# A change to a kernel

A Trainium2 kernel in Tile. Each change is traced through the code before it is run; then its result is given, and at the end why.

## The inputs

From the reference program:

~~~python
D_MODEL = 1024
BATCH = 1
SEQ = 2048
DEPTH = 1
CHUNK = 64
N_META = 16
D_MIX = D_MODEL
HEAD_DIM = 64
LRU_WIDTH = D_MIX // 4
LRU_HEADS = LRU_WIDTH // HEAD_DIM
CONV_A = 4
LRU_C = 8.0
FOX_WIDTH = D_MIX // 2
FOX_HEADS = FOX_WIDTH // HEAD_DIM
Q_BLOCK = 128
RWKV_WIDTH = D_MIX - LRU_WIDTH - FOX_WIDTH
RWKV_HEADS = RWKV_WIDTH // HEAD_DIM
W_RANK = 64
A_RANK = 64
G_RANK = 128
V_RANK = 32
GN_EPS = 64e-5
A_COLS = 2 * LRU_WIDTH
B_COLS = 3 * FOX_WIDTH + FOX_HEADS
C_COLS = 3 * RWKV_WIDTH + W_RANK + A_RANK + G_RANK
D_IN = A_COLS + B_COLS + C_COLS
C_SPLITS = (RWKV_WIDTH, 2 * RWKV_WIDTH, 3 * RWKV_WIDTH, 3 * RWKV_WIDTH + W_RANK, 3 * RWKV_WIDTH + W_RANK + A_RANK)
D_FF = 2816
CONV_F = 3
EPS = 1e-6
kernel_name = "hybrid_lru_fox_rwkv7_stream_block"
~~~

The reference program's inputs, by name, type and shape:

~~~text
x: float32 [1, 2048, 1024]
meta_tokens: float32 [16, 1024]
norm_mix_pre: float32 [1, 1024]
norm_mix_post: float32 [1, 1024]
norm_ffn_pre: float32 [1, 1024]
norm_ffn_post: float32 [1, 1024]
w_in: float32 [1, 1024, 3080]
w_out: float32 [1, 1024, 1024]
lru_conv_w: float32 [1, 4, 256]
lru_conv_b: float32 [1, 256]
lru_gate_a_w: float32 [1, 4, 64, 64]
lru_gate_a_b: float32 [1, 256]
lru_gate_x_w: float32 [1, 4, 64, 64]
lru_gate_x_b: float32 [1, 256]
lru_lambda: float32 [1, 256]
fox_f_bias: float32 [1, 8]
rwkv_mu: float32 [1, 1024]
rwkv_w0: float32 [1, 256]
rwkv_w_up: float32 [1, 64, 256]
rwkv_a0: float32 [1, 256]
rwkv_a_up: float32 [1, 64, 256]
rwkv_g_up: float32 [1, 128, 256]
rwkv_v0: float32 [0, 256]
rwkv_v_down: float32 [0, 256, 32]
rwkv_v_up: float32 [0, 32, 256]
rwkv_k_k: float32 [1, 256]
rwkv_k_a: float32 [1, 256]
rwkv_r_k: float32 [1, 4, 64]
rwkv_ln_w: float32 [1, 256]
rwkv_ln_b: float32 [1, 256]
ffn_up: float32 [1, 1024, 5632]
ffn_conv: float32 [1, 3, 5632]
ffn_down: float32 [1, 2816, 1024]
~~~

## The kernel

This version passes the check below. Parts that the changes do not touch are left out, as marked.

~~~python
from contextlib import ExitStack, nullcontext
import concourse.bass as bass
import concourse.tile as tile
from concourse import mybir
from concourse.masks import make_identity
from concourse._compat import with_exitstack
F32 = mybir.dt.float32
F32R = mybir.dt.float32r
BF16 = mybir.dt.bfloat16
I32 = mybir.dt.int32
AF = mybir.ActivationFunctionType
ALU = mybir.AluOpType
AX = mybir.AxisListType
PSUM = bass.MemoryType.PSUM
DRAM = bass.MemoryType.DRAM
P = 128
D = 1024
KD = D // P
META = 16
SEQ = 2048
# ... lines 21 to 26 left out
NFF = FF // P
# ... lines 28 to 31 left out
        self.ctx = ctx
# ... lines 33 to 39 left out
    def n(self, s):
        self.uid += 1
        return f"{s}_{self.uid}"
# ... lines 43 to 57 left out
    for _ in range(3):
# ... lines 59 to 61 left out
def rstd_from(nc, v, ss, width, apart=False):
    stt = nc.vector.scalar_tensor_tensor
    ms, hx, y, t = (v[:, i : i + 1] for i in range(4))
# ... lines 65 to 67 left out
    for _ in range(3):
# ... lines 69 to 72 left out
        stt(t, y, hx, y, op0=ALU.mult, op1=ALU.mult)
# ... lines 74 to 79 left out
    nc.scalar.activation(y, sums[0], AF.Sqrt, scale=1.0 / width, bias=ms)
    nc.vector.reciprocal(y, y)
    return y
def rstd_of(core, v, src, width, junk):
    ss = v[:, 4:5]
    if core.root:
        half = width // 2
        sums = ss, v[:, 5:6]
# ... lines 88 to 91 left out
    core.nc.scalar.activation(junk, src, AF.Square, accum_out=ss)
    return rstd_from(core.nc, v, ss, width, core.apart)
def norm_transpose(core, pools, psum, src, rows, gain, pieces):
# ... lines 95 to 97 left out
    junk = pools["st"].tile([P, D], BF16, tag="stv", name=core.n("xj"), bufs=1)
# ... lines 99 to 102 left out
def transpose_split(core, psum, xt, rows, pieces):
    nc = core.nc
    for k0 in range(0, KD, 4):
# ... lines 106 to 110 left out
        ks = slice(k0, k0 + 4)
# ... lines 112 to 120 left out
def load_parts(core, raws, src, hi, lo):
    pool, tag, bufs = raws
    raw = pool.tile(list(hi.shape), F32, tag=tag, name=core.n("raw"), bufs=bufs)
    core.loaded = core.nc.sync.dma_start(raw[:], src)
    core.nc.scalar.activation(hi, raw[:], AF.Copy)
    core.nc.vector.tensor_tensor(lo, raw[:], hi, op=ALU.subtract)
def mm3(nc, out, ah, al, bh, bl, first, last, more=False):
# ... lines 128 to 131 left out
    tiles = [(0, META)] + [(META + P * i, P) for i in range(SEQ // P)]
    cuts = ((0, 4, 7), (7, 10, 13), (13, 15, 17))[part]
    return [tiles[a:e] for a, e in zip(cuts, cuts[1:])]
def w_in_norm(core, pools, psum, x, meta, gain, part):
    blocks = []
    for b, tl in enumerate(w_in_tokens(part)):
        t0 = tl[0][0]
# ... lines 139 to 142 left out
    for t0, n, tl, hi, lo in blocks:
        for s, rows in tl:
            src = meta if s < META else x[s - META : s - META + rows, :]
# ... lines 146 to 149 left out
def w_in_weights(core, pools, w_in, c0, scr, part):
    if part == 0:
        src = w_in[:, c0 : c0 + P].rearrange("(k p) c -> p k c", p=P)
        pair = split_load(core, pools["w"], (pools["nt"], "nt_x", None), src, [P, KD, P], "w")
    else:
        pair = [pools["w"].tile([P, KD, P], F32R, tag=s, name=core.n(s)) for s in ("wh", "wl")]
    for t, kept in zip(pair, w_in_kept(scr, c0)):
        t = t[:].rearrange("p k c -> p (k c)").bitcast(F32)
        core.loaded = core.nc.sync.dma_start(*((kept, t) if part == 0 else (t, kept)))
    return pair
def w_in_step(core, pools, psum, weights, block, kind, c0, scr):
# ... lines 161 to 163 left out
    t0, n, tl, hi, lo = block
# ... lines 165 to 183 left out
    def turn():
        r0 = c0 - 1536
        pt = psum.tile([P, 4, P], F32, tag="mm", name=core.n("psv"))
        for i, (s, rows) in enumerate(tl):
# ... lines 188 to 216 left out
    for t0, n, tl, hi, lo in blocks:
# ... lines 218 to 227 left out
def w_in_part(core, pools, psum, w_in, blocks, scr, part):
# ... lines 229 to 231 left out
    waiting = [None]
    def step(*args):
        after = w_in_step(core, pools, psum, *args, scr)
        if waiting[0]:
            waiting[0]()
        waiting[0] = after
# ... lines 238 to 242 left out
    last = [(w_in_weights(core, pools, w_in, c0, scr, part), kind, c0) for kind, c0 in units[-2:]]
# ... lines 244 to 247 left out
def scratch(tc, ctx, core):
    dr = ctx.enter_context(tc.tile_pool(name="scr", bufs=1, space=DRAM))
    scr = {
# ... lines 251 to 260 left out
        "part": dr.tile([SEQ, D], F32, name="scr_part"),
# ... lines 262 to 267 left out
        scr[s] = dr.tile([512, T], F32, name="scr_" + s)
# ... lines 269 to 277 left out
    core.future = c.tile([META, META], F32, name="future")
    core.futureb, core.identb = (c.tile([P, P], BF16, name=s) for s in ("futureb", "identb"))
# ... lines 280 to 285 left out
    core.ones_row = c.tile([1, P], F32, name="ones_row")
    nc.vector.memset(core.ones_row[:], 1.0)
    core.ccol = c.tile([P, NKT, NH], F32, name="ccol")
    nc.vector.memset(core.ccol[:], 0.0)
    core.cref = c.tile([P, NKT, NH], F32, name="cref")
    core.ncref = c.tile([1, NKT, NH], F32, name="ncref")
    core.ctail = c.tile([NH, META], F32, name="ctail")
    nc.vector.memset(core.ctail[:], 0.0)
    core.ones_col = c.tile([P, 1], F32R, name="ones_col")
    nc.vector.memset(core.ones_col[:].bitcast(F32), 1.0)
    core.ones_64 = c.tile([META, 64], F32, name="ones_64")
    nc.vector.memset(core.ones_64[:], 1.0)
    core.ones_8 = c.tile([NH, 1], F32, name="ones_8")
    nc.vector.memset(core.ones_8[:], 1.0)
def gate_block(core, R, f_bias, scr, tl):
    nc = core.nc
    t0, n = tl[0][0], sum(r for _, r in tl)
    if t0 == 0:
        core.fb = core.const.tile([NH, 1], F32, name="fb")
# ... lines 305 to 347 left out
class Attn:
    ONES = 1
    def __init__(self, core, pool, psum, more, scr):
        self.core, self.pool, self.psum, self.more, self.scr = core, pool, psum, more, scr
# ... lines 352 to 354 left out
        self.pending, self.loads, self.steps, self.beside = None, [], [], iter(())
# ... lines 356 to 391 left out
    def keys(self, h, nt):
        nc, scr = self.nc, self.scr
        n = META + P * (nt - 1)
        r = slice(64 * h, 64 * h + 64)
        if n <= KHALF:
            i, half = divmod(self.place, 2)
# ... lines 398 to 415 left out
    def maxima(self, h, b, keys):
        nc, core, scr = self.nc, self.core, self.scr
        k1, k2, v1 = keys
        r = slice(64 * h, 64 * h + 64)
        t0, n, ref = META + 512 * b, 512, 4 * b
# ... lines 421 to 432 left out
        for i, (qo, rows, prior) in enumerate(qt):
            for ci in range(len(MAX_CUTS) - 1):
# ... lines 435 to 437 left out
                ps, last = self.mx(), e == prior + rows
# ... lines 439 to 465 left out
        nc, core, scr = self.nc, self.core, self.scr
        tt = nc.vector.tensor_tensor
# ... lines 468 to 474 left out
        for t, r0, src in ((k2, 0, "kh"), (q3, 0, "qh"), (k1, 0, "kh"), (k1, 64, "kl"), (q1, 0, "qh"), (q1, 64, "qh"), (q2, 0, "ql")):
# ... lines 476 to 526 left out
    def weights(self, h, b, keys, queries, fill):
        nc, core, scr = self.nc, self.core, self.scr
        k1, k2, v1 = keys
        q1, q2, bias = queries
        t0, n = META + 512 * b, 512
# ... lines 532 to 537 left out
        sums, done = {}, 0
        def group_scores(group):
            nonlocal done
            out = []
            for jj in range(0, len(group), 2):
# ... lines 543 to 546 left out
                for j, rows, c0, mw, mo in group[jj : jj + 2]:
                    w, ks = n - c0, P * j
# ... lines 549 to 554 left out
                    last = nc.scalar.activation(p[:rows, :w], ps[:rows, :w], AF.Exp, bias=bias[:rows, j : j + 1])
                    if mw:
                        last = nc.gpsimd.affine_select(
# ... lines 558 to 562 left out
        def group_values(group, ps_, start, end):
            if start:
                sums["po"] = self.psum.tile([P, 512], F32, tag="pv", name=core.n("po"), bufs=1)
                sums["acc"] = self.t([P, 512], "acc")
            po, acc = sums["po"], sums["acc"]
            for i, ((p, _), (j, rows, c0, mw, mo)) in enumerate(zip(ps_, group)):
                at = 64 * (i % 2)
# ... lines 570 to 594 left out
        def ending(po, acc):
# ... lines 596 to 605 left out
            rb = []
# ... lines 607 to 653 left out
        for half, bs in enumerate(((0, 1), (2, 3))):
# ... lines 655 to 671 left out
        for _ in self.beside:
            pass
        for _, _, f in self.later:
            f()
def columns(core, pool, psum, vecs, name, out=None):
# ... lines 677 to 680 left out
    at = 0
    rows = pool.tile([P, P], F32, tag="colrows", name=core.n("rows"))
    todo = list(vecs)
    done = 0
    while todo:
# ... lines 686 to 691 left out
        if at == P or not todo:
# ... lines 693 to 696 left out
            at = 0
# ... lines 698 to 703 left out
CH = 64
# ... lines 705 to 782 left out
class Rwkv:
# ... lines 784 to 789 left out
        self.core, self.pool, self.dpool, self.psum, self.epsum = core, pool, dpool, psum, epsum
        self.scr, self.k = scr, k
# ... lines 792 to 796 left out
        return self.psum.tile([P, 512], F32, tag="at", name=self.core.n("rps"), bufs=2)
# ... lines 798 to 811 left out
    def block(self, b):
# ... lines 813 to 817 left out
        tt = nc.vector.tensor_tensor
        stt = nc.vector.scalar_tensor_tensor
        flat = lambda t: t.rearrange("p c t -> p (c t)")
        half = lambda t, p: t[:, p * nch : (p + 1) * nch]
# ... lines 822 to 833 left out
        for rows, s, out in ((slice(0, 64), "w0_h", sig), (slice(64, 128), "a0_h", av)):
# ... lines 835 to 854 left out
        tt(sig, cs, sig, op=ALU.subtract)
# ... lines 856 to 889 left out
    def chunks(self, b, nch, sg, rav, bk, wc, bon):
        nc, k, core = self.nc, self.k, self.core
        tt = nc.vector.tensor_tensor
# ... lines 893 to 914 left out
        parts = 2 if nblk == 64 else 1
# ... lines 916 to 936 left out
        np_ = nblk * parts
        ix = self.t([P, 256], "ix")
        x3 = ix[:np_, : 16 * jw].rearrange("p (j s) -> p j s", s=16)
        nc.vector.tensor_copy(ix[:np_, : 16 * jw], k["unit"][parts][:np_, :])
        nc.vector.memset(ia[:np_, 0:256:17], 1.0)
        a3 = ia[:np_].rearrange("p (s t) -> p t s", t=16)
        tmp = self.t([P, 256], "itmp")
        for t in range(1, 16):
            m3 = tmp[:np_, : jw * (t + 1)].rearrange("p (j s) -> p j s", s=t + 1)
            nc.gpsimd.tensor_tensor(m3, x3[:, :, : t + 1], a3[:, t : t + 1, : t + 1].to_broadcast([np_, jw, t + 1]), op=ALU.mult)
            nc.vector.tensor_reduce(x3[:, :, t : t + 1], m3, axis=AX.X, op=ALU.add)
        dxv = dx[:ni].rearrange("i q (u j) s -> u (i q) (j s)", u=parts)
        for q in range(parts):
# ... lines 950 to 1034 left out
        gain = self.ps().rearrange("p (c a t) -> p c a t", a=2, t=64)
        for c in range(nch):
            for h in range(2):
                for p in range(2):
                    j = 2 * (p * nch + c) + h
                    nc.tensor.matmul(
                        gain[64 * h : 64 * h + 64, c, p], sc[:, j, 0:64], w3[:, j, 0:64],
                        start=c == 0 and p == 0, stop=False, skip_group_check=True,
                    )
        for c in range(nch):
            for h in range(2):
                hs = slice(64 * h, 64 * h + 64)
                for p in range(2):
                    nc.tensor.matmul(
                        gain[hs, c, p], gt[hs, p * nch + c], st[hs, c, p], start=False, stop=True,
                        skip_group_check=True,
                    )
            nc.vector.tensor_copy(st[:, c + 1], gain[:, c])
# ... lines 1053 to 1055 left out
        R_ = min(P, CH * nch)
# ... lines 1057 to 1060 left out
        on = og[:R_, 0:4].rearrange("p j t -> p (j t)")[:, : 256 * ntl].rearrange("p (q a t) -> p q a t", a=2, t=P)
        fo = og[:, 8:12].rearrange("p j t -> p (j t)")[:, : 2 * CH * nch].rearrange("p (a t) -> p a t", a=2)
        sm = self.t([P, 4, ntl * 2, 2], "gsm")
        mean, ss, r1, t0 = (sm[:R_, i] for i in range(4))
        v4 = lambda t: t.rearrange("p q a h t -> p (q a) h t")
        for h in range(2):
# ... lines 1067 to 1088 left out
            tt(v4(od)[:, :, h], pv, mh.to_broadcast([R_, 2 * ntl, 64]), op=ALU.subtract)
# ... lines 1090 to 1092 left out
        rsqrt(nc, r1, ss, t0)
# ... lines 1094 to 1098 left out
        for p in range(2):
# ... lines 1100 to 1108 left out
            nc.scalar.activation(
                fo[:, p], ps[:, :n], AF.Identity,
                scale=k["ln_w"][:, p : p + 1], bias=k["ln_b"][:, p : p + 1],
            )
            tt(fo[:, p], fo[:, p], bon[:, p * nch : (p + 1) * nch].rearrange("p c t -> p (c t)"), op=ALU.add)
            tt(fo[:, p], fo[:, p], pg[:, :n], op=ALU.mult)
        t0 = self.start(b) + a
        nc.sync.dma_start(
            self.scr["mix"][768:1024, t0 : t0 + n - a].rearrange("(p r) t -> r p t", r=P), fo[:, :, a:n]
        )
        yield
def lru_consts(core, pool, psum, w):
# ... lines 1121 to 1137 left out
    e, s, s2, acc, t, pos = (v[:, i] for i in range(6))
# ... lines 1139 to 1143 left out
    nc.vector.tensor_tensor(s2, s, s, op=ALU.mult)
    nc.vector.memset(acc, 1.0 / 17)
    for d in (15, 13, 11, 9, 7, 5, 3, 1):
        nc.vector.tensor_tensor(acc, acc, s2, op=ALU.mult)
# ... lines 1148 to 1159 left out
def lru_block(core, R, scr, k, b):
    nc = core.nc
    t0 = max(0, Rwkv.start(b))
    n = min(T, Rwkv.start(b + 1)) - t0
    c0 = PAD + t0
    tt = nc.vector.tensor_tensor
# ... lines 1166 to 1168 left out
    def raw(row, a):
        t = R.t([P, 260], "lraw", bufs=2)[:, : c0 + n - a]
        nc.sync.dma_start(t, scr["p"][row : row + P, a : c0 + n])
        return t
    for p in range(2):
# ... lines 1174 to 1193 left out
        tt(u, al, al, op=ALU.mult)
# ... lines 1195 to 1203 left out
        tt(y, y, ya, op=ALU.mult)
# ... lines 1205 to 1207 left out
        nc.sync.dma_start(scr["mix"][P * p : P * p + P, t0 : t0 + n], u)
        yield
class Banks:
    def __init__(self, core, pools):
        self.core, self.pools, self.wide, self.turn = core, pools, False, -1
    def next(self):
        if not self.wide:
            pool, tag, n = self.pools[-2]
        else:
            self.turn += 1
            ring = [p for p in self.pools for _ in range(p[2])]
            pool, tag, n = ring[self.turn % len(ring)]
        return pool.tile([P, 512], F32, tag=tag, name=self.core.n("pswo"), bufs=n)
def w_out_split(core, pool, w_out, scr):
    for k in range(KD):
        hi, lo = (pool.tile([P, D], F32R, tag="nt_x", name=core.n("wo")) for _ in range(2))
        load_parts(core, (pool, "nt_x", None), w_out[k * P : (k + 1) * P, :], hi[:], lo[:])
        for i, t in enumerate((hi, lo)):
            core.nc.sync.dma_start(scr["wo"][k, i], t[:].bitcast(F32))
        yield
def w_out_load(core, pool, scr):
    nc = core.nc
    wh = pool.tile([P, KD, D], F32R, tag="woh", name="woh", bufs=1)
    wl = pool.tile([P, KD, D], F32R, tag="wol", name="wol", bufs=1)
    for k in range(KD):
        for i, t in enumerate((wh, wl)):
            nc.sync.dma_start(t[:, k].bitcast(F32), scr["wo"][k, i])
    return wh, wl
def w_out_tile(core, pool, psum, scr, w, x, meta, gain, s, rows, v):
# ... lines 1237 to 1241 left out
    load_parts(core, (pool, "wr", 1), mixed, mh[:, :, :rows], ml[:, :, :rows])
    xt = pool.tile([P, D], F32, tag="wx", name=core.n("wx"))
    nc.sync.dma_start(xt[:rows], meta[s : s + rows, :] if s < META else x[s - META : s - META + rows, :])
    halves = []
    for c in range(2):
# ... lines 1247 to 1250 left out
        halves.append(ps)
    junk = [mh[:, 4 * c : 4 * c + 4].rearrange("p k t -> p (k t)") for c in range(2)]
    add_normed(core, pool, halves, rows, gain, xt, junk)
    nc.sync.dma_start(scr["h"][s : s + rows, :], xt[:rows])
    return xt, rstd_of(core, v[:rows], xt[:rows], D, mh[:rows].rearrange("p k t -> p (k t)"))
def add_normed(core, pool, halves, rows, gain, x, junk):
    nc = core.nc
    v = pool.tile([P, 8], F32, tag="rs2", name=core.n("rs2"))
    s0, s1 = v[:rows, 4:5], v[:rows, 5:6]
    for c, acc in ((0, s0), (1, s1)):
        nc.scalar.activation(junk[c][:rows], halves[c][:rows], AF.Square, accum_out=acc)
    if core.root:
        r1 = rstd_root(core, v[:rows], (s0, s1), D)
    else:
        nc.vector.tensor_tensor(s0, s0, s1, op=ALU.add)
        r1 = rstd_from(nc, v[:rows], s0, D, core.apart)
    for c in range(2):
        cs = slice(512 * c, 512 * c + 512)
        y = halves[c][:rows]
        nc.vector.scalar_tensor_tensor(y, y, r1, gain[:rows, cs], op0=ALU.mult, op1=ALU.mult)
        nc.vector.tensor_tensor(x[:rows, cs], x[:rows, cs], y, op=ALU.add)
def add_scaled(core, pool, halves, gain, x, junk):
    nc = core.nc
    v = pool.tile([P, 8], F32, tag="rs2", name=core.n("rs2"))
    sums = v[:, 4:5], v[:, 5:6]
    for y, acc in zip(halves, sums):
        nc.scalar.activation(junk, y, AF.Square, accum_out=acc)
    for c, y in enumerate(halves):
        nc.vector.tensor_tensor(y, y, gain[:, 512 * c : 512 * c + 512], op=ALU.mult)
    r1 = rstd_root(core, v, sums, D)
    for c, y in enumerate(halves):
        xc = x[:, 512 * c : 512 * c + 512]
        nc.vector.scalar_tensor_tensor(xc, y, r1, xc, op0=ALU.mult, op1=ALU.add)
HALO = 2
FFN_TILES = [(0, HALO)] + [(HALO + P * i, P) for i in range(SEQ // P)]
FBLK = 342
# ... lines 1287 to 1289 left out
PRODUCTS = {
    "p1": ("g0", "a0", "x"), "p5": ("s1", "t1", "y"), "p6": ("s2", "t2", "x"), "p3": ("s4", "b1", "y"),
    "p7": ("s3", "t3", "x"), "p2": ("g1", "a1", "z"), "p4": ("v1", "t4", "x"),
}
OPERANDS = list(PRODUCTS.values())
def ffn_norm(core, pool, psum, scr, s, rows, rs, gain, quarters, sup):
    nc = core.nc
    xt = pool.tile([P, D], F32, tag="nt_x", name=core.n("xt"))
    t0 = s + META - HALO
    nc.sync.dma_start(xt[:rows], scr["h"][t0 : t0 + rows, :])
    nc.vector.scalar_tensor_tensor(xt[:rows], xt[:rows], rs[:rows], gain[:rows], op0=ALU.mult, op1=ALU.mult)
    for half in range(2):
        ps = psum.tile([P, 4, P], F32, tag="mm", name=core.n("pst"))
        for k in range(HK):
            k0 = P * (HK * half + k)
            nc.tensor.transpose(ps[:, k, :rows], xt[:rows, k0 : k0 + P], core.ident[:rows, :rows])
        for i, blk in enumerate("ab"):
            b0 = FBLK * (2 * sup + i)
            a, e = max(s, b0), min(s + rows, b0 + FN)
            if a < e:
                core.evac(quarters[f"{blk}{half}"][:, :, a - b0 : e - b0], ps[:, :, a - s : e - s])
QUARTERS = ("a0", "a1", "b0", "b1", "t1", "t2", "t4")
def ffn_quarters(core, pool, sup):
    t = pool.tile([P, len(QUARTERS), HK, FN], F32, tag="q", name=core.n("q"))
    q = {s: t[:, i] for i, s in enumerate(QUARTERS)}
    used = SEQ + HALO - FBLK * (2 * sup + 1)
    if used < FN:
        for s in ("b0", "b1"):
            core.nc.gpsimd.memset(q[s][:, :, used:], 0.0)
    return q
def ffn_sums(core, q, after=nullcontext):
    q["t3"] = q["b0"]
    for k in range(HK):
        for o, x, y in (("t1", "b0", "a0"), ("t2", "b1", "t1"), ("t3", "b1", "b0"), ("t4", "a1", "t2")):
            with after():
                core.nc.gpsimd.tensor_tensor(q[o][:, k], q[x][:, k], q[y][:, k], op=ALU.subtract)
            yield
def split(core, hi, lo, src, eng=None):
    core.nc.scalar.activation(hi, src, AF.Copy)
    (eng or core.nc.vector).tensor_tensor(lo, src, hi, op=ALU.subtract)
def ffn_operand(core, pools, q, i):
    core.slot = (getattr(core, "slot", -1) + 1) % len(pools)
    t = pools[core.slot].tile([P, 2, HK, FN], F32R, tag="xo", name=core.n("xo"))
    split(core, t[:, 0], t[:, 1], q[OPERANDS[i][1]])
    return t
SUMS = ("s2", "s4", "s3", "s1")
def up_sums(core, pool, w_up, scr, js):
    nc = core.nc
    tt = nc.gpsimd.tensor_tensor
    n = HK // 2
    for j, z in ((j, n * i) for j in js for i in range(2)):
# ... lines 1341 to 1345 left out
        tt(v1, v0, v1, op=ALU.add)
        for o, x, y in ((v0, g0, v0), (g0, v1, g0), (g1, g1, g0)):
            tt(o, x, y, op=ALU.subtract)
# ... lines 1349 to 1351 left out
def down_sums(core, raws, w_down, scr, after):
    nc = core.nc
    for k in range(DOWN_PAIRS):
        l0, r0, l1, r1 = q = [raws.tile([P, 512], F32, tag="uq", name=core.n("ds")) for _ in range(4)]
        for i, t in enumerate(q):
            at = P * (2 * k + i // 2)
            nc.sync.dma_start(t[:], w_down[at : at + P, 512 * (i % 2) : 512 * (i % 2) + 512])
        for i, (o, x, y) in enumerate(((l0, r0, l0), (r0, r1, r0), (r1, r1, l0), (l1, l1, r1))):
            with after():
                nc.gpsimd.tensor_tensor(o[:], x[:], y[:], op=ALU.subtract)
            yield
        for i, t in enumerate(q):
            nc.sync.dma_start(scr["ds"][k, :, 512 * i : 512 * i + 512], t[:])
SUM_OF = {"s1": ("v0", "v1", ALU.add), "s2": ("s1", "g0", ALU.subtract), "s4": ("g1", "s2", ALU.subtract),
          "s3": ("g0", "v0", ALU.subtract)}
class UpWeights:
    def __init__(self, core, raws, ring, w_up, scr, j, sup):
        self.core, self.raws, self.ring, self.w_up, self.scr, self.j = core, raws, ring, w_up, scr, j
        self.own = sup == 0 and j not in EARLY
        self.raw = {s: self.load(s) for s in ("g0", "v0", "v1", "g1")} if self.own else {}
    def new(self):
        return self.raws.tile([P, HK, P], F32, tag="uq", name=self.core.n("uq"))
    def load(self, s):
        raw, j = self.new(), self.j
        if s in SUMS:
            src = self.kept(s)
        else:
            r0, c0 = 512 * int(s[1]), FF * (s[0] == "v") + P * j
            src = self.w_up[r0 : r0 + 512, c0 : c0 + P].rearrange("(k p) c -> p k c", p=P)
        self.core.nc.sync.dma_start(raw[:], src)
# ... lines 1382 to 1385 left out
    def operand(self, i):
        core, s = self.core, OPERANDS[i][0]
        if not self.own:
            raw = self.load(s)
        elif s in SUMS:
            x, y, op = SUM_OF[s]
            raw = self.raw[s] = self.raw["v0"] if s == "s3" else self.new()
            core.nc.gpsimd.tensor_tensor(raw[:], self.raw[x][:], self.raw[y][:], op=op)
            core.nc.sync.dma_start(self.kept(s), raw[:])
        else:
            raw = self.raw[s]
        self.ring.append(self.ring.pop(0))
        t = self.ring[-1].tile([P, 2, HK, P], F32R, tag="uw", name=core.n("uw"))
        split(core, t[:, 0], t[:, 1], raw[:], core.nc.gpsimd if i in POOLED[self.own] else None)
# ... lines 1400 to 1411 stand in the diff
    nc = core.nc
    tt, stt = nc.vector.tensor_tensor, nc.vector.scalar_tensor_tensor
    turn = 1
    units = [(sup, j) for sup in range(SUPERS) for j in range(NFF)]
    ahead = UpWeights(core, raws, ring, w_up, scr, 0, 0)
    ws = [ahead.operand(i) for i in range(7)]
    xs = [tokens(0, i) for i in range(7)]
    def conv(src, u, j, n):
        y = pool.tile([P, FBLK], F32, tag="uy", name=core.n("uy"), bufs=UY)
        cc = u * NFF + j
        core.taken = nc.scalar.activation(y[:, :n], src[:, 2 : n + 2], AF.Copy, scale=cw[:, 88 + cc : 89 + cc])
        for i in (1, 0):
            core.conved = stt(
                y[:, :n], src[:, i : n + i], cw[:, 44 * i + cc : 44 * i + cc + 1], y[:, :n], op0=ALU.mult, op1=ALU.add
# ... lines 1426 to 1429 left out
    def ending(g, v, j, b0, n):
        core.pooled = nc.gpsimd.tensor_tensor(v[:, :n], g[:, :n], v[:, :n], op=ALU.mult)
        nc.sync.dma_start(scr["ff"][P * j : P * j + P, b0 : b0 + n], v[:, :n])
    for at, (sup, j) in enumerate(units):
        b0 = [FBLK * (2 * sup + i) for i in range(2)]
        n = [min(FBLK, SEQ - b) for b in b0]
        s = lambda tag: pool.tile([P, FN], F32, tag=tag, name=core.n(tag), bufs=1 if tag == "u2" else 2)[:]
        between(sup, j)
        more = at + 1 < len(units)
        if more:
            ahead = UpWeights(core, raws, ring, w_up, scr, *units[at + 1][::-1])
        ws_next, bank = [], {}
        turn ^= 1
        for i, (name, (_, _, at_)) in enumerate(PRODUCTS.items()):
            w, x = ws[i], xs[i]
            first = at_ not in bank
            if first:
                bank[at_] = banks[turn].tile([P, 512], F32, tag="up", name=core.n("psu"))[:, :FN]
            ps = bank[at_]
            for k in range(HK):
                mm3(nc, ps, w[:, 0, k], w[:, 1, k], x[:, 0, k], x[:, 1, k], first and k == 0, k == HK - 1, not first)
            if j == NFF - 1 and more:
                xs[i] = tokens(sup + 1, i)
            if more:
                ws_next.append(ahead.operand(i))
# ... lines 1455 to 1463 left out
            elif name == "p3":
# ... lines 1465 to 1470 left out
            elif name == "p2":
# ... lines 1472 to 1474 left out
                ending(gb, vb, j, b0[1], n[1])
            else:
                src = ps
                if not more:
                    src = s("ga")
                    nc.scalar.activation(src, ps, AF.Copy)
                va = conv(src, 1, j, n[0])
                ending(ga, va, j, b0[0], n[0])
        ws = ws_next
DOWN_PRODUCTS = {
    "p1": ("a0", "l0"), "p5": ("s1", "t1"), "p7": ("s3", "t3"), "p6": ("s2", "t2"), "p2": ("a1", "l1"),
    "p3": ("s4", "r1"), "p4": ("b1", "t4"),
}
DOWN_SIDE = ("a0", "b1", "a1", "s1", "s2", "s3", "s4")
DOWN_PAIRS = NFF // 2 - 1
DOWN_CUT = DOWN_PAIRS // 2
def down_visits(pairs):
    for half in range(2):
        for pair in range(pairs):
            first = DOWN_CUT * pair // pairs + DOWN_CUT * half
            yield half, pair, range(first, first + DOWN_CUT)
DOWN_SUMS = ("t1", "t3", "t4", "t2")
DOWN_POOLED = (2, 5)
def down_operands(core, raw, slot, w_down, scr, k, some=range(len(DOWN_PRODUCTS))):
    out, of = [], list(DOWN_PRODUCTS.values())
    for i in some:
        s, t = of[i][1], raw()
        if s in DOWN_SUMS:
            a = 512 * DOWN_SUMS.index(s)
            src = scr["ds"][k, :, a : a + 512]
        else:
            r0, c0 = P * (2 * k + int(s[1])), 512 * (s[0] == "r")
            src = w_down[r0 : r0 + P, c0 : c0 + 512]
        core.nc.sync.dma_start(t, src)
        hl = slot()
        split(core, hl[:, 0], hl[:, 1], t, core.nc.gpsimd if i in DOWN_POOLED else None)
        out.append(hl)
    return out
class Down:
# ... lines 1514 to 1543 stand in the diff
                mm3(nc, ps[name][:], *side[s], wk[:, 0], wk[:, 1], k == ks[0], last)
        if rest:
            ps["rb"] = self.bank()
            rest, side = rest(), self.side(DOWN_PAIRS, pair)
            for name, s, c in (("p2", "a", 0), ("p3", "a", 512), ("p4", "b", 0), ("rb", "b", 512)):
                for i in range(2):
                    wh, wl = (rest[i][:, j, c : c + 512] for j in range(2))
                    mm3(nc, ps[name][:], *side[f"{s}{i}"], wh, wl, name == "rb" and i == 0, i == 1)
        la, rb, lb, u2, ra = (
            pool.tile([P, 512], F32, tag=s, name=core.n(s))[:]
            for pool, s in zip(self.epool, ("la", "rb", "lb", "u2", "ra"))
        )
        tt = nc.vector.tensor_tensor
        core.copied = nc.scalar.activation(la, ps["p1"][:], AF.Copy)
        nc.scalar.activation(rb, ps["p5"][:], AF.Copy)
        nc.scalar.activation(lb, ps["p7"][:], AF.Copy)
        tt(u2, la, ps["p6"][:], op=ALU.add)
        tt(ra, u2, rb, op=ALU.add)
# ... lines 1562 to 1592 stand in the diff
LATE = 8
HELD = 7, 8
class Beside:
    def __init__(self, pace):
        self.pace, self.due, self.gens = pace, 0.0, []
    def add(self, gen):
        self.gens.append(gen)
    def step(self):
        while self.gens:
            try:
                next(self.gens[0])
                return True
            except StopIteration:
                self.gens.pop(0)
        return False
    def advance(self):
        self.due += self.pace if self.gens else 0.0
        while self.due >= 1.0:
            self.due -= 1.0
            if not self.step():
                break
    def finish(self):
        while self.step():
            pass
def recurrences(core, R, lk, f_bias, scr, blocks, part):
# ... lines 1618 to 1620 left out
    for b in ((0, 1, 2), (3, 4, 5), (6, 7, 8))[part]:
        gen = R.block(b)
        while next(gen) != R.SOLVED:
# ... lines 1624 to 1627 left out
_INS = [
# ... lines 1629 to 1631 left out
    "rwkv_r_k", "rwkv_ln_w", "rwkv_ln_b", "ffn_up", "ffn_conv", "ffn_down",
]
_OUTS = [((1, SEQ, D), "float32")]
@with_exitstack
def hybrid_block_kernel(ctx: ExitStack, tc: tile.TileContext, args, out):
    a = {s: v[0] if s != "meta_tokens" else v for s, v in args.items()}
    nc = tc.nc
    core = Core(tc, ctx)
    scr = scratch(tc, ctx, core)
# ... lines 1641 to 1643 left out
    def run(gen):
        for _ in gen:
            pass
    def pool(es, name, bufs, **kw):
        return es.enter_context(tc.tile_pool(name=name, bufs=bufs, **kw))
    right = {"side": "right"}
    early = {"reuse_waits": "tile"}
    def spread(pl, vec, name):
        t = pl.tile([P, D], F32, tag=name, name=name)
        nc.sync.dma_start(t[:], vec.rearrange("(o n) -> o n", o=1).broadcast_to([P, D]))
# ... lines 1654 to 1656 left out
    with ExitStack() as p1:
        core.const = pool(p1, "const1", 1)
# ... lines 1659 to 1664 left out
        with ExitStack() as p1a:
# ... lines 1666 to 1668 left out
            sums = up_sums(core, pool(p1a, "us", 1), a["ffn_up"], scr, EARLY)
            split_out = w_out_split(core, pools["nt"], a["w_out"], scr)
            following = w_in_norm(core, pools, ps_mm, x, meta, g_pre, 0)
            for part in range(3):
                blocks = following
                if part == 0:
# ... lines 1675 to 1678 left out
                units = w_in_part(core, pools, ps_mm, a["w_in"], blocks, scr, part)
                for _ in range(READY if part == 0 else 0):
                    next(units)
                if part == 0:
                    attn_consts(core)
                    rk = rwkv_consts(
                        core, gp, ps_ae,
                        {
                            s[5:]: (v.rearrange("h d -> (h d)") if s == "rwkv_r_k" else v)
                            for s, v in a.items() if s.startswith("rwkv_")
# ... lines 1689 to 1701 left out
                for i, _ in enumerate(units, READY + 1 if part == 0 else 1):
                    if i == READY + 1:
                        beside.add(recurrences(core, R, lk, a["fox_f_bias"], scr, blocks, part))
                    beside.advance()
                    if part and (i % 2 == 0 or part == 1 and i > 1):
                        with tc.issue_after(core.loaded.ins):
                            next(split_out if i % 2 else sums, None)
                run(sums) if part == 2 else None
                if part < 2:
                    following = w_in_norm(core, pools, ps_mm, x, meta, g_pre, part + 1)
        beside.finish()
        for _ in R.ending:
            pass
        rec.close()
        p2 = ExitStack()
        ps_wo = [pool(p2, "ps_wo", 2, space=PSUM, **right)]
        with ExitStack() as p1b:
            more = pool(p1b, "ps_more", 1, space=PSUM, **right, **early)
            at = Attn(core, pool(p1b, "ap", 2, **early), pool(p1b, "ps_at", 1, space=PSUM), more, scr)
# ... lines 1721 to 1731 stand in the diff
        xo = [pool(p3, f"xo{i}", 1, **early) for i in range(3)]
        tiles = [
            [(i, f, r) for i, (f, r) in enumerate(FFN_TILES) if f < FBLK * 2 * s + FBLK + FN and f + r > FBLK * 2 * s]
            for s in range(SUPERS)
        ]
        rs = {}
        with p2:
            ps_wo.append(pool(p2, "ps_wo2", 1, space=PSUM, **right))
            banks = Banks(core, [(ps_f[0], "up", 3), (ps_wo[0], "wo", 2), (ps_wo[1], "wo", 1)])
            g_post = spread(pool(p2, "gpost", 1, **right), a["norm_mix_post"], "g_post")
            wp = pool(p2, "wp", 2, **right)
            core.apart = True
            w = w_out_load(core, wp, scr)
            todo = list(tiles[0])
            quarters = {0: ffn_quarters(core, qp, 0)}
            for i, (f, rows) in enumerate(FFN_TILES):
                with tc.issue_after(at.steps[-2].ins) if i in HELD else nullcontext():
                    _, rs[i] = w_out_tile(
# ... lines 1750 to 1753 left out
                if i >= LATE and todo:
                    q, f, rows = todo.pop(0)
                    ffn_norm(core, np_, ps_n, scr, f, rows, rs[q], g_fpre, quarters[0], 0)
                    if not todo:
                        run(ffn_sums(core, quarters[0]))
        ps_f.append(pool(p3, "ps_f1", 3, space=PSUM, **early))
        uw += [pool(p3, "uw1", UWB, **early)] * UWB
        xo += [pool(p3, f"xo{i}", 1, **early) for i in range(3, XO)]
        up = pool(p3, "up", 2, **early)
        sums, ws, down = [iter(())], {}, []
        def slot():
            down.append(down.pop(0))
            home = down[-1]
            return home.tile([P, 2, 512], F32R, tag="dw", name=core.n("dw")) if hasattr(home, "tile") else home
        def between(sup, j):
            for _ in range(1 + (j % 4 == 3) if sup else 0):
                next(later, None)
            sup += 1
            if j == 1 and sup < SUPERS:
                quarters[sup] = ffn_quarters(core, qp, sup)
                todo[:] = tiles[sup]
# ... lines 1775 to 1782 stand in the diff
                    k = DOWN_FROM.index(j)
                    some = range(min(len(DOWN_PRODUCTS), len(down) - len(DOWN_PRODUCTS) * k))
                    ws[k] = down_operands(core, raw, slot, a["ffn_down"], scr, k, some)
            elif todo:
                q, f, rows = todo.pop(0)
                ffn_norm(core, np_, ps_n, scr, f, rows, rs[q], g_fpre, quarters[sup], sup)
                if not todo:
                    sums.append(ffn_sums(core, quarters[sup], lambda: tc.issue_after(core.pooled.ins)))
            else:
                for _ in range(2):
                    next(sums[-1], None)
        later = down_sums(core, tmp, a["ffn_down"], scr, lambda: tc.issue_after(core.pooled.ins))
        ffn_up(
            core, tmp, uw, up, ps_f, a["ffn_up"], cw, scr, between,
            lambda sup, i: ffn_operand(core, xo, quarters[sup], i),
        )
# ... lines 1799 to 1812 stand in the diff
        ended = core.taken.ins, core.conved.ins
        def weights(c):
            have = ws.setdefault(c, [])
# ... lines 1816 to 1822 stand in the diff
            return have
# ... lines 1824 to 1843 stand in the diff
    import concourse.tile as _tile
    from concourse import mybir as _mybir
    from concourse.bass_utils import run_bass_kernel_spmd as _run
    nc = _bacc.Bacc("TRN2", target_bir_lowering=False, num_devices=1, dynamic_dma_scratch_size=2048)
    arrays, args = {}, {}
    for name in _INS:
        a = _np.ascontiguousarray(inputs[name])
        arrays[f"in_{name}_dram"] = a
        args[name] = nc.dram_tensor(
            f"in_{name}_dram", a.shape, _mybir.dt.from_np(a.dtype), kind="ExternalInput"
        ).ap()
    shape, dtype = _OUTS[0]
    out = nc.dram_tensor("out_0_dram", shape, _mybir.dt.from_np(_np.dtype(dtype)), kind="ExternalOutput").ap()
    with _tile.TileContext(nc, schedule_with_timeline_sim=True) as tc:
# ... lines 1858 to 1860 left out
~~~

## The check

Each version is built for the chip and then run in the instruction-level simulator with its race detector on. The run must end, and the outputs must be finite and agree with the reference within bounds. A version can fail by a data race, a semaphore race, a deadlock, NaN or inf, wrong values, a read of memory that it has not written, or a refusal by the build. The simulator fills memory that was never written with NaN and refuses most reads of bytes that still belong to an earlier tile. Tile gives a tile its slot at its first write; tiles of one tag take their slots in the order in which the code first writes them, while other ready work may be reordered; a deadlock over slots is found when the kernel is built.

## Change 1, to the kernel above

~~~diff
--- before.py
+++ after.py
@@ -1400,12 +1400,15 @@
         return t
 EARLY = range(1, NFF, 2)
 POOLED = (3, 6), (6,)
-DOWN_KEPT, DOWN_NORM = 9, 3
-DOWN_SLOTS = 5, 9, 8
-DOWN_TURNS = (2, 3), (0, 5), (1, 9), (2, 5)
+DOWN_KEPT = 9
+DOWN_SLOTS = 5, 7, 1, 2, 10
+DOWN_TURNS = (3, 2), (4, 5), (0, 5), (4, 5), (1, 7), (2, 1)
 DOWN_FROM = 13, 17
-DOWN_HELD = 4
+DOWN_HELD = 2, 4
 DOWN_REST = 6
+DOWN_AHEAD = 2
+DOWN_STORED = 6
+DOWN_PARTS, DOWN_NORMS, DOWN_OUT = 2, 5, 7
 DOWN_RAWS = 8
 UWA, UWB, XO, UY, RAWS = 4, 6, 8, 6, 10
 def ffn_up(core, raws, ring, pool, banks, w_up, cw, scr, between, tokens):
@@ -1514,30 +1517,46 @@
     def __init__(self, core, spool, fpool, epool, psum, scr, gain, out):
         self.core, self.spool, self.fpool, self.epool, self.psum = core, spool, fpool, epool, psum
         self.scr, self.gain, self.out = scr, gain, out
+        self.sides, self.due = 0, []
+    def after(self, sides, fn):
+        self.due.append((self.sides + sides, fn))
     def side(self, k, pair):
         core, nc = self.core, self.core.nc
         u = self.fpool.tile([P, 8, P], F32, tag="u", name=core.n("u"))
         src = self.scr["ff"][2 * P * k : 2 * P * (k + 1), 2 * P * pair : 2 * P * (pair + 1)]
-        nc.sync.dma_start(u[:, 0:4].rearrange("p (j i) t -> p j (i t)", j=2), src.rearrange("(j p) t -> p j t", p=P))
+        load = nc.sync.dma_start(
+            u[:, 0:4].rearrange("p (j i) t -> p j (i t)", j=2), src.rearrange("(j p) t -> p j t", p=P)
+        )
         if k == DOWN_PAIRS:
             fo = self.fpool.tile([P, 2, 4, P], F32R, tag="fo", name=core.n("fo"))
             split(core, fo[:, 0], fo[:, 1], u[:, 0:4])
-            return {s: (fo[:, 0, i], fo[:, 1, i]) for i, s in enumerate(("b0", "a0", "b1", "a1"))}
-        tt = nc.gpsimd.tensor_tensor
-        b0, a0, b1, a1, s1, s2, s3, s4 = (u[:, i] for i in range(8))
-        tt(s1, b0, b1, op=ALU.add)
-        tt(s2, s1, a0, op=ALU.subtract)
-        tt(s3, a0, b0, op=ALU.subtract)
-        tt(s4, a1, s2, op=ALU.subtract)
-        fo = self.fpool.tile([P, 2, 7, P], F32R, tag="fo", name=core.n("fo"))
-        split(core, fo[:, 0], fo[:, 1], u[:, 1:8])
-        return {s: (fo[:, 0, i], fo[:, 1, i]) for i, s in enumerate(DOWN_SIDE)}
+            side = {s: (fo[:, 0, i], fo[:, 1, i]) for i, s in enumerate(("b0", "a0", "b1", "a1"))}
+        else:
+            tt = nc.gpsimd.tensor_tensor
+            b0, a0, b1, a1, s1, s2, s3, s4 = (u[:, i] for i in range(8))
+            tt(s1, b0, b1, op=ALU.add)
+            tt(s2, s1, a0, op=ALU.subtract)
+            tt(s3, a0, b0, op=ALU.subtract)
+            tt(s4, a1, s2, op=ALU.subtract)
+            fo = self.fpool.tile([P, 2, 7, P], F32R, tag="fo", name=core.n("fo"))
+            split(core, fo[:, 0], fo[:, 1], u[:, 1:8])
+            side = {s: (fo[:, 0, i], fo[:, 1, i]) for i, s in enumerate(DOWN_SIDE)}
+        self.sides += 1
+        while self.due and self.due[0][0] <= self.sides:
+            with core.tc.issue_after(load.ins):
+                self.due.pop(0)[1]()
+        return side
+    def finish(self):
+        while self.due:
+            self.due.pop(0)[1]()
     def bank(self):
         return self.psum.tile([P, 512], F32, tag="dn", name=self.core.n("psd"))
-    def pair(self, pair, ks, weights, rest=None):
+    def pair(self, pair, ks, weights, ahead, rest=None):
         core, nc = self.core, self.core.nc
         ps = {s: self.bank() for s in DOWN_PRODUCTS}
-        for k in ks:
+        for i, k in enumerate(ks):
+            if i == DOWN_AHEAD:
+                self.due.insert(0, (self.sides + 1, ahead))
             side, w = self.side(k % DOWN_PAIRS, pair), weights(k)
             for (name, (s, _)), wk in zip(DOWN_PRODUCTS.items(), w):
                 last = k == ks[-1] and not (rest and name in ("p2", "p3", "p4"))
@@ -1562,31 +1581,42 @@
         tt(rb, rb, lb, op=ALU.add)
         tt(lb, lb, u2, op=ALU.add)
         tt(rb, rb, u2, op=ALU.add)
-        for i, row in enumerate(((lb, rb), (la, ra)) if rest else ()):
-            t0 = P * (2 * pair + i)
-            pt = self.spool.tile([P, D], F32, tag="hx", name=core.n("pt"))
-            nc.sync.dma_start(pt[:], self.scr["part"][t0 : t0 + P, :])
-            for c, y in enumerate(row):
-                nc.gpsimd.tensor_tensor(y, y, pt[:, 512 * c : 512 * c + 512], op=ALU.add)
         for y, name in ((la, "p2"), (ra, "p3"), (lb, "p4"), (rb, "rb")):
             if name in ps:
                 tt(y, y, ps[name][:], op=ALU.add)
         return (la, ra), (lb, rb), u2
-    def first(self, pair, ks, weights):
-        nc = self.core.nc
-        for i, halves in zip((1, 0), self.pair(pair, ks, weights)):
+    def first(self, pair, ks, weights, ahead):
+        core, nc = self.core, self.core.nc
+        a, b, _ = self.pair(pair, ks, weights, ahead)
+        def store(i, halves):
             t0 = P * (2 * pair + i)
             for c, y in enumerate(halves):
-                self.core.stored = nc.sync.dma_start(self.scr["part"][t0 : t0 + P, 512 * c : 512 * c + 512], y)
-    def second(self, pair, ks, weights, rest):
+                core.stored = nc.sync.dma_start(self.scr["part"][t0 : t0 + P, 512 * c : 512 * c + 512], y)
+        self.after(DOWN_STORED, lambda: store(1, a))
+        self.after(DOWN_STORED, lambda: store(0, b))
+    def second(self, pair, ks, weights, ahead, rest):
         core, nc = self.core, self.core.nc
-        a, b, junk = self.pair(pair, ks, weights, rest)
-        for i, halves in ((1, a), (0, b)):
-            t0 = P * (2 * pair + i)
-            hx = self.spool.tile([P, D], F32, tag="hx", name=core.n("hx"))
-            nc.sync.dma_start(hx[:], self.scr["h"][META + t0 : META + t0 + P, :])
-            add_scaled(core, self.spool, halves, self.gain, hx, junk)
-            nc.sync.dma_start(self.out[t0 : t0 + P, :], hx[:])
+        a, b, junk = self.pair(pair, ks, weights, ahead, rest)
+        rows = [(P * (2 * pair + i), halves) for i, halves in ((1, a), (0, b))]
+        sums = {}
+        def parts():
+            for t0, halves in rows:
+                pt = self.spool.tile([P, D], F32, tag="hx", name=core.n("pt"))
+                nc.sync.dma_start(pt[:], self.scr["part"][t0 : t0 + P, :])
+                for c, y in enumerate(halves):
+                    nc.gpsimd.tensor_tensor(y, y, pt[:, 512 * c : 512 * c + 512], op=ALU.add)
+        def norms():
+            for t0, halves in rows:
+                hx = self.spool.tile([P, D], F32, tag="hx", name=core.n("hx"))
+                nc.sync.dma_start(hx[:], self.scr["h"][META + t0 : META + t0 + P, :])
+                add_scaled(core, self.spool, halves, self.gain, hx, junk)
+                sums[t0] = hx
+        def stores():
+            for t0, hx in sums.items():
+                nc.sync.dma_start(self.out[t0 : t0 + P, :], hx[:])
+        self.after(DOWN_PARTS, parts)
+        self.after(DOWN_NORMS, norms)
+        self.after(DOWN_OUT, stores)
 READY = 13
 PACE = 2.0
 WIDE = (0, 5)
@@ -1721,11 +1751,11 @@
             pool(p1b, "pad", 1, **right).tile([P, 24832], F32, name="pad")
             at.run(pool(p1b, "mt", 1, **right, **early))
     qp = pool(ctx, "qp", 1, **early)
-    np_ = pool(ctx, "np", DOWN_NORM, **early)
     gf = pool(ctx, "gf", 1, **early)
     with ExitStack() as p3:
         ps_n = pool(p3, "ps_n", 2, space=PSUM, **early)
         ps_f = [pool(p3, "ps_f0", 3, space=PSUM, **early)]
+        np_ = pool(p3, "np", 3, **early)
         tmp = pool(p3, "tmp", RAWS, **early)
         g_fpre = spread(gf, a["norm_ffn_pre"], "g_fpre")
         uw = [pool(p3, "uw0", UWA, **early)] * UWA
@@ -1775,8 +1805,7 @@
             elif j == 1:
                 kept = qp.tile([P, DOWN_KEPT, 2, 512], F32R, tag="q", name=core.n("qd"))
                 down.extend(kept[:, i] for i in range(DOWN_KEPT))
-                for pl, tag in [(np_, "nt_x")] * DOWN_NORM + [(gf, "g_fpre")]:
-                    down.append(pl.tile([P, 2, 512], F32R, tag=tag, name=core.n("kd"))[:])
+                down.append(gf.tile([P, 2, 512], F32R, tag="g_fpre", name=core.n("kd"))[:])
             elif sup == SUPERS:
                 if j in DOWN_FROM:
                     raw = lambda: tmp.tile([P, 512], F32, tag="uq", name=core.n("raw"))[:]
@@ -1799,14 +1828,14 @@
     with ExitStack() as p4:
         ps_d = pool(p4, "ps_d", 8, space=PSUM, **early)
         dpf = pool(p4, "dpf", 2, **early)
+        dwr = pool(p4, "dwr", DOWN_RAWS, **early)
         dpe = pool(p4, "dpe0", 1, **early)
         g_fpost = dpe.tile([P, D], F32, tag="gain", name="g_fpost")
         dpo = pool(p4, "dpo", 2, **early)
         dws = [pool(p4, f"dw{i}", n, **early) for i, n in enumerate(DOWN_SLOTS[:2])]
         dpe = [dpe] * 2 + [pool(p4, "dpe1", 1, **early)] * 3
         dwn = pool(p4, "dwn", 1, **early)
-        dwr = pool(p4, "dwr", DOWN_RAWS, **early)
-        dws.append(pool(p4, "dw2", DOWN_SLOTS[2], **early))
+        dws += [pool(p4, f"dw{i + 2}", n, **early) for i, n in enumerate(DOWN_SLOTS[2:])]
         down[:0] = [dws[i] for i, n in DOWN_TURNS for _ in range(n)]
         steps = Down(core, dpo, dpf, dpe, ps_d, scr, g_fpost, out)
         pairs = SEQ // (2 * P)
@@ -1816,7 +1845,7 @@
             if len(have) < len(DOWN_PRODUCTS):
                 raw = lambda: dwr.tile([P, 512], F32, tag="dq", name=core.n("raw"))[:]
                 with ExitStack() as behind:
-                    for ins in ended if c < DOWN_HELD else ():
+                    for ins in ended if c in range(*DOWN_HELD) else ():
                         behind.enter_context(tc.issue_after(ins))
                     some = range(len(have), len(DOWN_PRODUCTS))
                     have += down_operands(core, raw, slot, a["ffn_down"], scr, c % DOWN_PAIRS, some)
@@ -1824,20 +1853,23 @@
         rest = []
         def last():
             return rest
-        for half, pair, ks in down_visits(pairs):
+        visits = list(down_visits(pairs))
+        for (half, pair, ks), following in zip(visits, visits[1:] + visits[-1:]):
+            def ahead(pair=pair, half=half, last=following[2][-1]):
+                weights(last)
+                if half == 0 and pair == DOWN_REST:
+                    for i in range(2):
+                        rest.append(dwn.tile([P, 2, D], F32R, tag=f"r{i}", name=core.n("dwn")))
+                        at = P * (2 * DOWN_PAIRS + i)
+                        load_parts(core, (dpo, "hx", None), a["ffn_down"][at : at + P, :], rest[i][:, 0], rest[i][:, 1])
             if half == 0:
-                steps.first(pair, ks, weights)
+                steps.first(pair, ks, weights, ahead)
                 if pair == 1:
                     gain = a["norm_ffn_post"].rearrange("(o n) -> o n", o=1).broadcast_to([P, D])
                     nc.sync.dma_start(g_fpost[:], gain)
-                if pair == DOWN_REST:
-                    with tc.issue_after(core.copied.ins), tc.issue_after(core.stored.ins):
-                        for i in range(2):
-                            rest.append(dwn.tile([P, 2, D], F32R, tag=f"r{i}", name=core.n("dwn")))
-                            at = P * (2 * DOWN_PAIRS + i)
-                            load_parts(core, (dpo, "hx", None), a["ffn_down"][at : at + P, :], rest[i][:, 0], rest[i][:, 1])
             else:
-                steps.second(pair, ks, weights, last)
+                steps.second(pair, ks, weights, ahead, last)
+        steps.finish()
 def kernel(**inputs):
     import numpy as _np
     import concourse.bacc as _bacc
~~~

### Trace

1. The diff, hunk by hunk.
 - Constants: `DOWN_SLOTS`, `DOWN_TURNS`, `DOWN_HELD`; new `DOWN_AHEAD`, `DOWN_STORED`, `DOWN_PARTS`, `DOWN_NORMS`, `DOWN_OUT`.
 - `Down.side`: keeps its load, counts `self.sides`, runs due closures under `issue_after(load.ins)`. `pair` inserts `ahead` into the due list.
 - Part reads leave `pair`. `first` defers its stores to DRAM `part`; `second` defers parts, norms and output stores (tag `hx`; tiles `la`, `ra`, `lb`, `rb`, `u2`).
 - `np_` moves from `ctx` to `p3`; its three slots leave `down`.
 - `p4`: `dwr` is opened earlier; weight pools become dw0..dw4.
 - `weights`: the hold covers `range(*DOWN_HELD)`, chunks 2 and 3.
 - The visit loop makes `ahead`, which loads the last chunk of the following visit, and the rest weights at half 0, pair 6.

2. Space. A weight slot [P, 2, 512] is 4,096 bytes per partition. Old dw pools: 5+9+8 = 22 slots. New: 5+7+1+2+10 = 25, so +12,288 bytes. `np_` gave three slots and no longer lives through p4: −12,288 bytes, since its tag `nt_x` holds [P, 1024] F32 or the same 4,096 bytes. `dwr` only moves. The sum is unchanged; no refusal on space follows.

3. Ring count. NFF = 2816/128 = 22, so `DOWN_PAIRS` = 10, `DOWN_CUT` = 5, and there are 8 pairs. `down` holds 9 kept slices plus one gf tile = 10. At k = 0, `min(7, 10)` = 7 slots are taken; at k = 1, `min(7, 3)` = 3. Ten rotations restore the order. The turns then prepend 2+5+5+5+7+1 = 25, giving 35 = five chunks of 7. Per pool a cycle asks dw0 5, dw1 7, dw2 1, dw3 2, dw4 10, equal to its bufs. The counts agree.

4. Visits. `first = 5*pair//8` gives, in half 0, 0,0,1,1,2,3,3,4. The windows are 0–4, 0–4, 1–5, 1–5, 2–6, 3–7, 3–7, 4–8. A ring of five chunks serves these only if a new chunk takes the slots of the chunk that leaves the window, so slot order must equal chunk order. Question: does `ahead` keep that order?

5. Pair 0 by hand. i = 0: side, `sides` = 1, `weights(0)` already full. i = 1: `sides` = 2, `weights(1)` has 3 and loads 4 more. i = 2: `self.due.insert(0, (self.sides + 1, ahead))` puts (3, ahead) in front. Then `side, w = self.side(k % DOWN_PAIRS, pair), weights(k)` calls `side` first. There `sides` becomes 3 and `self.due[0][0] <= self.sides` holds, so `ahead` runs `weights(last)` with `last=following[2][-1]`, the end of pair 1's window: 4. Chunk 4 is therefore loaded before `weights(2)`, and chunk 3 follows at i = 3. At i = 4 chunk 4 is already full. The slot order is 0, 1, 4, 2, 3.

6. Slots, from the turns:
 - chunk 0: kept 0–6
 - chunk 1: kept 7, kept 8, gf, dw3 ×2, dw4 ×2
 - chunk 4: dw4 ×3, dw0 ×4
 - chunk 2: dw0 ×1, dw4 ×5, dw1 ×1
 - chunk 3: dw1 ×6, dw2 ×1
 The total of pool slots is 4+7+7+7 = 25, one full cycle.

7. Later trips. Pair 1 (0–4) at i = 2 loads chunk 5 into chunk 0's slots; chunk 0 was last used at that pair's i = 0. Good. Pair 2 looks ahead to 5, already full. Pair 3 (1–5) loads chunk 6 into chunk 1's; chunk 1 was last used at i = 0. Good. Pair 4 (2–6) at i = 2 loads chunk 7 into the next seven homes: dw4 ×3 and dw0 ×4, which are chunk 4's. Chunk 4 is read by the very matmuls that follow at i = 2, then in pairs 5, 6 and 7 (4–8, i = 0).

8. Can another freed slot serve? In dw4 chunk 2's five tiles are free after pair 4's i = 0, so chunk 7's three can be placed there if any free slot will do. In dw0 the five bufs are four of chunk 4 and one of chunk 2. Chunk 7 needs four; only one is free. Three tiles must wait for chunk 4's tiles to be released, and a release depends on all accessors, the reads in pairs 5, 6 and 7 included.

9. Can those reads come first? Pair 5 (3–7) needs all seven products of chunk 7 at i = 4 to finish its accumulation. Its seven `dn` banks stay occupied until then. Pair 6 needs seven new banks of a pool of 8, so only one is free, and its reads of chunk 4 for the other products cannot start, whatever reordering is allowed. Pair 7 stands behind pair 6 in the same ring. So chunk 7 waits for chunk 4's last reads, those wait for pair 5's banks, and the banks wait for chunk 7. The cycle is closed on every schedule. It is no overwrite: dw0 tiles are fresh pool tiles, so the slot wait holds the bytes safe. The old code called `weights` only as the loop reached each k, giving order 0,1,2,3,4.

10. Deferred first-half stores. A pair ends at S; the store is due at S+6, while the next pair writes `la` (one buf) after S+5. The new `la` waits for a store traced later, behind the load of side S+6. That load needs `u` of S+4, whose split needs `fo` of S+2; its matmuls belong to the pair in progress and do not need the new `la`. No second cycle is found here.

11. Second half. A pair has 5+1 = 6 sides. Parts run at S+2, norms at S+5, stores at S+7, and the next pair's parts at S+8, so the due list stays in order. `u2` as junk is used at S+5, before the next pair writes it after S+6. `hx` has two bufs, used in pairs: pt, pt, then hx, hx, stored before the next pt. `steps.finish()` drains the end. `part` of each row is stored in half 0 long before its read.

12. Rest weights: loaded in half 0, pair 6, before `last` is read in half 1. GpSimd adds of `pt` touch only SBUF, so the Trainium skill's bar on GpSimd in PSUM does not apply to them. `core.tc` is set in lines left out.

13. Weighing: the certain fault is the swapped chunk order 0, 1, 4, 2, 3, which makes chunk 7 wait for dw0 slots that chunk 4 holds through pair 7. Nothing else found comes earlier. The forecast is a deadlock over slots, found when the kernel is built.

Verdict before the run: it deadlocks (chance of passing: 5 in 100).

### Result

The version deadlocked.

~~~text
DeadlockException: Deadlock detected!
Tile dw_5002_29669 (needed by I-29670, InstActivation from kernel.py::1328) is waiting for a slot of tag 'dw' of pool 'dw0' (bufs=5); all of that tag's slots are held by dw_4852_28794, dw_4854_28799, dw_4856_28804, dw_4858_28809, dw_5000_29664.
Tile fo_5048_30003 (needed by I-30004, InstActivation from kernel.py::1328) is waiting for a slot of tag 'fo' of pool 'dpf' (bufs=2); all of that tag's slots are held by fo_5032_29916, fo_5046_29969.
Tile u_5069_30102 (needed by I-30103, InstDMACopy from kernel.py::1527) is waiting for a slot of tag 'u' of pool 'dpf' (bufs=2); all of that tag's slots are held by u_5047_29997, u_5049_30027.
Tile psd_5043_29961 (needed by I-29991, InstMatmult from kernel.py::128) is waiting for a slot of tag 'dn' of pool 'ps_d' (bufs=8); all of that tag's slots are held by psd_5020_29783, psd_5021_29784, psd_5022_29785, psd_5038_29956, psd_5039_29957, psd_5040_29958, psd_5041_29959, psd_5042_29960.
Tile dw_5058_30053 (needed by I-30054, InstActivation from kernel.py::1328) is waiting for a slot of tag 'dw' of pool 'dw4' (bufs=10); all of that tag's slots are held by dw_4846_28779, dw_4848_28784, dw_4850_28789, dw_4968_29462, dw_4970_29467, dw_4994_29649, dw_4996_29654, dw_4998_29659, dw_5054_30043, dw_5056_30048.
If the tiles on a line above must be live at the same time, raise bufs= for their tag or give some of them another tag.
  line 1889, in kernel: with _tile.TileContext(nc, schedule_with_timeline_sim=True) as tc:
~~~

## Trying a fix

Steps 5 to 9 found it: `dw_5002_29669` lacks a `dw0` slot; `dw_4852_28794` to `dw_4858_28809` are chunk 4's four, `dw_5000_29664` chunk 7's first. `psd_5043_29961` is the bank wait. `ahead` must leave chunks of the current window to the loop.

~~~diff
--- before.py
+++ after.py
@@ -1856,6 +1856,7 @@
         visits = list(down_visits(pairs))
         for (half, pair, ks), following in zip(visits, visits[1:] + visits[-1:]):
-            def ahead(pair=pair, half=half, last=following[2][-1]):
-                weights(last)
+            def ahead(pair=pair, half=half, ks=ks, last=following[2][-1]):
+                if last not in ks:
+                    weights(last)
                 if half == 0 and pair == DOWN_REST:
                     for i in range(2):
~~~

Pair 0 now loads 2, 3, 4 as the loop reaches them, so chunk 2 holds three `dw4` and four `dw0` slots. Chunk 7 inherits these after chunk 2's last use in pair 4. Every later look-ahead still loads one new chunk, and space is unchanged. The remaining risk is a second fault in the second half, in deferred stores or the `hx` order, which the failed build never reached; the counts there agree. Chance of passing: 82 in 100.

The patched version passed the check.

The run confirms that the order was the fault; the patched version was not run on a chip. The patch cures it, giving up pair 0's early chunk 4. "Every later look-ahead still loads one new chunk" is false: pairs 2 and 5 of each half load none, and neither do pairs 0 and 7 of the second half. "chunk 7's first" holds in `dw0` only. "must leave" is too strong: `ahead` could load 2, 3, 4 in order. The deferred stores were not tested alone.

## Why change 1 failed

The deciding rule is Tile's, and the message shows it: a tile gets its slot at its first write, in code order within a tag, and holds it until its last accessor. A later chunk must therefore find, in the pools at its places in the ring, slots whose last reads do not wait for that chunk. First loading the chunks in the order in which they leave the window is enough for that here. Before the change, `weights` ran only as the loop reached each k, which kept that order.

On a chip. The build stops while the instructions are being ordered, so no program exists and nothing reaches a chip.

The trace in hindsight. The forecast was right, by the real cause. Steps 5 to 8 decided it, and the message shows the predicted slots: one `dw0` tile placed, the next waiting.

Step 4's "slot order must equal chunk order" is too strict. Within one pool a chunk may take any free slot, as step 8 says: chunk 7's three `dw4` tiles got slots while chunk 4's three were still held.

Step 9 is false in its bank count. "Its seven `dn` banks stay occupied until then": three stay, since four products of chunk 7 had weights. "so only one is free": 1 + 4 = 5 are free, and pair 6 got five. Its "reads of chunk 4 for the other products cannot start" holds, but the reason given is incomplete. By name order `fo_5048_30003` is pair 6's side for chunk 4, and it waits for the two `fo` slots. `fo_5032_29916`, likely pair 5's side for chunk 7, holds one, and `fo_5046_29969`, likely pair 6's side for chunk 3, holds the other. The cycle still closes, through pair 6's sixth bank and pair 7 behind it.

Steps 10 and 11 found no second cycle, and the patched version passed with `DOWN_STORED = 6` unchanged. Step 11's "`part` of each row is stored in half 0" is false for pairs 6 and 7: they end at sides 35 and 40, so their stores run at sides 41 and 46, in the first pair of the second half. Those stores still come before the reads of the same rows in the code. Step 12 rested on left-out lines for `core.tc`.

To carry over. When a prefetch is added to a ring of slots sized to a moving window, list the order of first loads in the first trips too, and check, pool by pool, that each later load can take slots whose last reads do not wait for that load.
